# A change to a kernel

A Trainium2 kernel in raw Bass. Each change is traced through the code before it is run; then its result is given, and at the end why.

## The inputs

From the reference program:

~~~python
D_MODEL = 1024
BATCH = 1
SEQ = 1024
DEPTH = 2
CHUNK = 64
N_META = 16
Q_BLOCK = 128
A_HEADS = 4
A_DH = 64
A_DV = 2 * A_DH
A_QK = A_HEADS * 2 * A_DH
A_W = A_HEADS * A_DV
B_HEADS = 8
B_DH = 64
B_W = B_HEADS * B_DH
EVEN_W = A_W + B_W
EVEN_SPLITS = (A_QK, A_QK, A_W, A_W, B_W, B_W, B_W, B_W)
EVEN_IN = 2 * A_QK + 2 * A_W + 4 * B_W
C_HEADS = 8
C_NOPE = 128
C_ROPE = 64
C_DV = 128
C_QK = C_NOPE + C_ROPE
Q_LORA = 512
KV_LORA = 256
C_W = C_HEADS * C_DV
ODD_SPLITS = (Q_LORA, KV_LORA, C_ROPE, C_W)
ODD_IN = Q_LORA + KV_LORA + C_ROPE + C_W
ROPE_THETA = 10000.0
LN_EPS = 1e-5
RMS_EPS = 1e-6
ALPHA = (2.0 * DEPTH) ** 0.25
BETA = (8.0 * DEPTH) ** -0.25
N_EVEN = (DEPTH + 1) // 2
N_ODD = DEPTH // 2
kernel_name = "hybrid_diff_stickbreak_mla_streaming"
_drawn_inputs = setup_inputs
def setup_inputs(seed: int = 0) -> dict:
    key = jax.random.key(seed)
    k = jax.random.split(key, 18)
    n = jax.random.normal
    f32 = jnp.float32
    return {
        "x": n(k[0], (BATCH, SEQ, D_MODEL), f32),
        "meta": n(k[1], (N_META, D_MODEL), f32),
        "ln_g": 1.0 + 0.02 * n(k[2], (DEPTH, D_MODEL), f32),
        "ln_b": 0.02 * n(k[3], (DEPTH, D_MODEL), f32),
        "ev_w_in": n(k[4], (N_EVEN, D_MODEL, EVEN_IN), f32) * D_MODEL ** -0.5,
        "ev_w_out": n(k[5], (N_EVEN, EVEN_W, D_MODEL), f32) * (EVEN_W ** -0.5 * BETA),
        "ev_lam_q1": 0.1 * n(k[6], (N_EVEN, A_DH), f32),
        "ev_lam_k1": 0.1 * n(k[7], (N_EVEN, A_DH), f32),
        "ev_lam_q2": 0.1 * n(k[8], (N_EVEN, A_DH), f32),
        "ev_lam_k2": 0.1 * n(k[9], (N_EVEN, A_DH), f32),
        "ev_subln": 1.0 + 0.02 * n(k[10], (N_EVEN, A_DV), f32),
        "od_w_in": n(k[11], (N_ODD, D_MODEL, ODD_IN), f32) * D_MODEL ** -0.5,
        "od_q_norm": 1.0 + 0.02 * n(k[12], (N_ODD, Q_LORA), f32),
        "od_w_uq": n(k[13], (N_ODD, Q_LORA, C_HEADS * C_QK), f32) * Q_LORA ** -0.5,
        "od_kv_norm": 1.0 + 0.02 * n(k[14], (N_ODD, KV_LORA), f32),
        "od_w_ukv": n(k[15], (N_ODD, KV_LORA, C_HEADS * (C_NOPE + C_DV)), f32) * KV_LORA ** -0.5,
        "od_w_out": n(k[16], (N_ODD, C_W, D_MODEL), f32) * (C_W ** -0.5 * BETA),
    }
def setup_inputs(seed=0):
    import zlib
    import numpy as np
    out = dict(_drawn_inputs(seed))
    spreads = {}
    factors = {'meta': 4.227,
     'ev_lam_q1': 64.0,
     'ev_lam_k1': 6.28,
     'ev_lam_q2': 4.479,
     'ev_lam_k2': 8.0,
     'ev_subln': 8.0,
     'od_q_norm': 8.0,
     'od_w_uq': 2.98,
     'od_kv_norm': 8.0}
    for name, (base, spread) in spreads.items():
        noise = np.random.default_rng([zlib.crc32(name.encode()), seed]).standard_normal(out[name].shape)
        drawn = base * np.exp(spread * noise) if base else spread * noise
        out[name] = jnp.asarray(drawn.astype(out[name].dtype))
    for name, factor in factors.items():
        out[name] = (out[name] * factor).astype(out[name].dtype)
    return out
~~~

## The kernel

This version passes the check below. Parts that the changes do not touch are left out, as marked.

~~~python
import concourse.bass as bass
from concourse import mybir
from collections import namedtuple
from contextlib import ExitStack
import math
import numpy as np
F32 = mybir.dt.float32
F32R = mybir.dt.float32r
BF16 = mybir.dt.bfloat16
F16 = mybir.dt.float16
ALU = mybir.AluOpType
ACT = mybir.ActivationFunctionType
AX_X = mybir.AxisListType.X
META, SEQ, D = 16, 1024, 1024
TOK = META + SEQ
# ... lines 16 to 25 stand in the diff
SCALE192 = 192 ** -0.5
# ... lines 27 to 29 left out
QL_T, KVL_T = 4, 2
MASKED = -1.0e30
NRING = 3
SCORE_BANKS = ((2, 3, 4), (2, 3, 4))
TURN_BANKS = ((5, 6), (5, 6), (5, 6))
META_Q = NB
def keys_of(i):
    return META if i == META_Q else META + 128 * (i + 1)
def score_chunks(i):
# ... lines 39 to 42 left out
        return [(0, n // 2), (n // 2, n // 2)]
# ... lines 44 to 49 stand in the diff
    top = blocks[-1] + 1
# ... lines 51 to 60 left out
KT_OF = {"q0": KD, "k0": KD, "v0": KD, "g0": KD, "cq": KD, "ckv": KD, "kpe": KD, "g1": KD,
         "kn": KVL_T, "vn": KVL_T, "qn": QL_T, "qr": QL_T}
def proj(kind, u):
    return [("P", kind, u, c) for c in range(len(CHUNKS))]
def between(a, b):
    return [step for pair in zip(a, b) for step in pair]
def make_groups():
    groups, tsteps = [], []
# ... lines 69 to 78 left out
GROUPS, TSTEPS = make_groups()
# ... lines 80 to 87 left out
def chunk_of(i):
    q0, _ = query_cols(i)
    return next(c for c, (c0, w) in enumerate(CHUNKS) if q0 + 128 <= c0 + w)
# ... lines 91 to 93 left out
def queries(u, chunks):
    qn = proj("qn", u)[chunks]
# ... lines 96 to 104 stand in the diff
    left = []
    for n, (gate, (kind, c, j)) in enumerate(zip(gates, sums)):
# ... lines 107 to 116 left out
def in_attention(layer):
    if layer == 0:
        out = proj("q0", 0)[1:]
# ... lines 120 to 126 stand in the diff
        out += proj("kn", u) + proj("vn", u) + queries(u, slice(0, None))
    return out
BEFORE, WITHIN = [before_attention(n) for n in range(2)], [in_attention(n) for n in range(2)]
PROJ = [s for s in BEFORE[0] + WITHIN[0] + BEFORE[1] + WITHIN[1] if s[0] == "P"]
TILES = [[s[1:3] for s in BEFORE[n] + WITHIN[n] if s[0] == "P" and s[1] != "rms0" and s[3] == 0] for n in range(2)]
O_STEPS = [("O", 0, b) for b in [META_Q] + list(range(NB))] + [("O", 1, b) for b in range(NB)]
O_AT = {s: n for n, s in enumerate(O_STEPS)}
WEIGHTS = TILES[0] + [("y", n) for n in range(NB + 1)] + TILES[1] + [("y", n) for n in range(NB + 1, 2 * NB + 1)]
# ... lines 135 to 140 stand in the diff
TABLE_NS = 1283
NEAR = {"pe": 0, "act": 0, "dve": 0, "pool": 0, "sp": 0}
RANK = {"pe": "SXTVp", "act": "TSEYQPW", "dve": "PTSMCYFWO", "pool": "CDGQVWO", "sp": "FLO"}
# ... lines 144 to 146 left out
        self.lines, self.ended, self.turns, self.turned = {}, {}, [], {}
        self.free = dict.fromkeys(RANK, 0)
        self.order = {e: [] for e in RANK}
        self.banks = banks
    def put(self, engine, line, step, ns, after=(), tail=0, table=None):
        self.lines.setdefault((engine, line), []).append((step, ns, [k for k in after if k], tail, table))
# ... lines 153 to 194 left out
def weave(layer):
    L = Lines(len(TURN_BANKS[layer]), "exp" if layer else None)
    units = range(HEADS if layer else UNITS)
    groups = [g for u in units for g in unit_groups(layer, u)]
# ... lines 199 to 203 left out
        c0, w = CHUNKS[c]
# ... lines 205 to 217 left out
        _, t, m, c = s
        g, i, slot = TSTEPS[t]
        _, kind, u, head, _ = GROUPS[g]
        chunks = score_chunks(i)
        w = chunks[c][1]
        after = [freed(s_steps[n - len(banks)])] if n >= len(banks) else []
# ... lines 224 to 252 left out
    ring, stored = [], []
    for g in groups:
        _, kind, u, head, blocks = GROUPS[g]
        turns = turns_of(blocks)
        for k, tiles in enumerate(turns):
            n, cols = 0, 0
            wide = META if blocks == [META_Q] else 256
# ... lines 260 to 265 left out
            used = ("pe", ring[-NRING]) if len(ring) >= NRING else None
            L.put_turned(step, ("act", "T", step, 0.86 * cols + 60, [("pe", step), used], 100),
# ... lines 268 to 274 stand in the diff
        if kind == "B":
# ... lines 276 to 291 left out
        if kind == "A" and g == unit_groups(0, u)[-1]:
# ... lines 293 to 308 left out
            stored = [("sp", ("Y", unit_groups(layer, UNITS - 2)[-1]))]
# ... lines 310 to 318 left out
    for at, k in enumerate(WO_ORDER[layer]):
# ... lines 320 to 338 left out
    turn = {s: n for n, s in enumerate(within)}
    for s in within:
        _, kind, u, c = s
        c0, w = CHUNKS[c]
        before = [read(within[turn[s] - 2])] if turn[s] >= 2 else []
# ... lines 344 to 383 left out
        if kind in ("v0", "vn") and c == 2:
# ... lines 385 to 391 left out
            for k in range(3):
                v = ("VT", layer, u, k)
# ... lines 394 to 407 stand in the diff
    return L
def make_orders():
    order = {e: [] for e in RANK}
    def every(step, *engines):
        for e in engines or order:
            order[e].append(step)
    def projected(s):
# ... lines 415 to 420 stand in the diff
        if layer == 0:
# ... lines 422 to 432 left out
        for engine, steps in weave(layer).run().items():
            order[engine] += steps
    for s in O_STEPS[NB + 1:]:
        if s not in FILLS[1]:
            every(("OA", *s[1:]), "dve")
# ... lines 438 to 443 stand in the diff
TURN_BEFORE, TURN_BANK = {}, {}
# ... lines 445 to 509 left out
V_TILES = [[0, 1, 2], [3, 4, 5], [6, 7, 8]]
# ... lines 511 to 518 left out
def trunk_kernel(nc, ht, x, meta, w0, wo0, w1, wuq_n, wuq_r, wukv, wo1, lng, lnb, lam, subln,
                 qnorm, kvnorm, dist, masks, eyeb, rope, out):
    yd = nc.dram_tensor("y_scratch", (2, UNITS, 128, TOK), F32, kind="Internal").ap()
    gd = nc.dram_tensor("gate_scratch", (HEADS, 128, TOK), F32, kind="Internal").ap()
    hd = nc.dram_tensor("h1_scratch", (SEQ, D), F32, kind="Internal").ap()
    ctx = ExitStack()
    with ctx:
# ... lines 526 to 533 left out
        wsp = sb("wsp", [128, 2, 2, KD, 128], F32R)
        eye = sb("eye", [128, 128], F32)
        ones = sb("ones", [128, 128], F32)
# ... lines 537 to 539 left out
        small = sb("small", [128, 64], F32)
        lamv = sb("lamv", [128, 4, DH], F32)
        eps = sb("eps", [128, 2], F32)
        rmsg = sb("rmsg", [128, 8], F32)
        wok = big[:, :, :, 0:D]
# ... lines 545 to 552 left out
        otmp = sb("otmp", [64, 256], F32, st)
# ... lines 554 to 556 left out
        xin = sb("xin", [128, KD, TOK], F32, st2)
        st2.close()
        ring = sb("ring", [128, NRING, 2, 512], F32R, st)
# ... lines 560 to 576 left out
        gtmp = sb("gtmp", [128, 2, TOK], F32, st2)
# ... lines 578 to 585 left out
        gate1 = sb("gate1", [128, TOK], F32, st)
# ... lines 587 to 590 left out
        kpe = sb("kpe", [128, TOK], F32R, st)
# ... lines 592 to 598 left out
        sb("pad_to_ropet", [128, 4 * TOK - 2 * D + 4 * 9 * 128 + 3 * TOK + NRING * 1024 + 4 * TOK], F32, st)
# ... lines 600 to 612 stand in the diff
            tr_done tr_hi tr_lo pv_done o_tmp o_evac sq_done unit_done y_stored_0 y_stored_1
# ... lines 614 to 616 left out
        S = {n: sem(n) for n in names}
        def raw_out(layer, k):
            return pre[k // 2][:, k % 2, :] if layer == 0 and k < EARLY_WO else woraw[:, 1, k, 0:D]
        def out_bank(n, half):
            if n == NB:
                return bank[(4, 7)[half]]
            return bank[2 * ((n - (NB + 1) * (n > NB)) % 2) + half]
        def slot(name, n):
            return S[f"{name}_{n % 2}"]
# ... lines 626 to 657 left out
            return STORE_AT["Y", unit_groups(layer, UNITS - 2)[-1]]
# ... lines 659 to 662 left out
        def _(sp):
            def weights(upto):
                while issued[0] <= min(upto, len(WEIGHTS) - 1):
                    n = issued[0]
                    kind, u = WEIGHTS[n]
                    if n >= 2:
                        sp.wait_ge(S["w_ready"], n - 1)
                    if kind == "y":
                        _, layer, b = O_STEPS[u]
                        c0, _ = query_cols(b)
                        for k in (1, 0):
                            arrived(sp, "y_stored", last_store(layer) - k)
                        dst = wraw[:, n % 2, 0:(KD - 1) * 128].rearrange("p (k c) -> p k c", k=KD - 1)
                        src = yd[layer, 0:KD - 1, :, c0:c0 + 128].rearrange("u p c -> p u c")
                    else:
                        dst, src = wraw[:, n % 2, 0:KT_OF[kind] * 128], w_src(kind, u)
                    sp.dma_start(dst, src).then_inc(slot("w_raw", n), 16)
                    issued[0] += 1
            def out_weight(layer, k):
# ... lines 682 to 686 left out
                if layer and k == QL_T + KVL_T:
                    sp.wait_ge(S["y_done"], NB + 1)
# ... lines 689 to 691 left out
                    sp.wait_ge(S["proj_done"], (LAST1 if layer else LAST0) + 1)
# ... lines 693 to 701 stand in the diff
            sp.dma_start(lamv[:, :, :], lam).then_inc(S["consts"], 16)
# ... lines 703 to 709 stand in the diff
                if s[0] == "WL":
                    out_weight(*s[1:])
                if s[0] == "P":
                    if s == ("P", "cq", 0, 0):
                        sp.wait_ge(S["tr_lo"], T_TURN[("O", 0, NB - 1), 1] + 1)
                        all_arrived(sp, "h_stored", NB)
# ... lines 716 to 722 stand in the diff
                        sp.wait_ge(S["unit_done"], u + 1)
                        dst, src = yd[0, u], ot[:, :]
                    else:
# ... lines 726 to 729 left out
                        else:
                            sp.wait_ge(S["o_evac"], s[1] + 1)
                        dst, src = yd[layer, u, :, c0:c0 + w], bufs(layer)["ot"][:, c0:c0 + w]
                    sp.dma_start(dst, src).then_inc(slot("y_stored", STORE_AT[s]), 16)
                if s[0] == "L":
                    if s[1] == 0:
# ... lines 736 to 742 stand in the diff
                        sp.wait_ge(S["proj_evac"], PTURN["P", "qr", HEADS - 2, 2] + 1)
                    else:
                        sp.wait_ge(S["o_evac"], unit_groups(0, UNITS - 1)[-1] + 1)
# ... lines 746 to 766 left out
        def _(pool):
# ... lines 768 to 820 left out
            def clear_meta_values(layer):
# ... lines 822 to 827 left out
                for part in range(2):
                    ins = nc.gpsimd.tensor_scalar(bufs(layer)["vtok"][:, :, part, 0, :],
                                                  eye[:, :].unsqueeze(1).to_broadcast([128, 2, 128]), 0.0, 0.0,
                                                  ALU.mult, ALU.mult)
# ... lines 832 to 840 stand in the diff
                if y_parts[0]:
# ... lines 842 to 847 stand in the diff
                    pool.wait_ge(S["y_gated"], gated[0])
# ... lines 849 to 863 left out
                    pool.wait_ge(S["o_evac"], unit_groups(0, u - 2)[-1] + 1)
# ... lines 865 to 874 left out
            def gate_group(g):
                _, _, u, _, blocks = GROUPS[g]
                c0, w = group_cols(g)
                for i in blocks:
                    pool.wait_ge(S["proj_evac"], PTURN["P", "g0", u, chunk_of(i)] + 1)
                pool.wait_ge(S["o_evac"], g + 1)
                nc.gpsimd.tensor_tensor(ot[:, c0:c0 + w], ot[:, c0:c0 + w], gate[:, c0:c0 + w], ALU.mult)\
                    .then_inc(S["y_gated"], 1)
# ... lines 883 to 888 stand in the diff
            for s in ORDER["pool"]:
# ... lines 890 to 951 left out
# ... lines 952 to 960 stand in the diff
                c0, w = CHUNKS[c]
                if c == 0 and j == 0:
                    act.wait_ge(S["proj_evac"], last_turn(*(("cq", QL_T - 1) if kind == "ncq" else ("ckv", KVL_T - 1))) + 1)
                    act.wait_ge(S["proj_evac"], last_turn("kpe", 0) + 1)
# ... lines 965 to 968 left out
            def root(kind, c):
                src = bank[2 + c][:, 0:CHUNKS[c][1]]
                act.wait_ge(S["lat_sum"], LAT_SUM_AT[kind, c, LAT_TILES[kind] - 1] + 1)
                A(src, src, ACT.Sqrt, bias=eps[:, 0:1], scale=1.0 / (128 * lat[kind][1])).then_inc(S["lat_root"], 1)
            def evacuate(s):
                _, kind, u, c = s
# ... lines 975 to 981 stand in the diff
                if kind == "k0":
                    for m in range(2):
                        ins = A(kst[0:64, u % 2, m, cc], src[64 * m:64 * m + 64, 0:w], ACT.Copy)
                elif kind == "q0":
                    for m in range(2):
                        ins = A(qst[0:64, m, 0, cc], src[64 * m:64 * m + 64, 0:w], ACT.Copy, scale=q_scale(u))
                elif kind == "g0":
                    if c == 0 and u >= 1:
                        if u - 1 < A_UNITS:
                            act.wait_ge(S["proj_evac"], last_turn("rms0", u - 1) + 1)
                        else:
                            act.wait_ge(S["y_gated"], GATED[unit_groups(0, u - 1)[-1]])
                    if u < A_UNITS:
                        ins = A(gate[:, cc], src[:, 0:w], ACT.Tanh, scale=0.5)
                    else:
                        ins = A(gate[:, cc], src[:, 0:w], ACT.Sigmoid)
                elif kind == "g1":
                    if c == 0 and u >= 2:
                        arrived(act, "g_stored", u - 2)
                    ins = A(gtmp[:, u % 2, cc], src[:, 0:w], ACT.Sigmoid)
                elif kind in ("kpe", "qr"):
                    if s == ("P", "qr", 0, 0):
                        act.wait_ge(S["proj_evac"], turn)
                        act.wait_ge(S["lat_sum"], len(LAT_SUMS))
                    elif ROTATED[s] > 1:
                        act.wait_ge(S["proj_evac"], ROTATES[ROTATED[s] - 2] + 1)
                    for z in range(4):
                        a = 32 * (z ^ 1)
                        ins = A(rtmp[32 * z:32 * z + 32, 0, 0:w], src[a:a + 32, 0:w], ACT.Copy)
                elif kind == "kn":
                    ins = A(kh[:, u % 2, 0, cc], src[:, 0:w], ACT.Copy)
                elif kind == "qn":
                    ins = A(qh[:, 0, cc], src[:, 0:w], ACT.Copy)
                ins.then_inc(S["proj_hi"], 1)
# ... lines 1016 to 1073 left out
            def turned_weights(g, k):
# ... lines 1075 to 1080 left out
                A(R[0:rows, r % NRING, 0, 0:w], bank[T_BANK[t]][0:rows, 0:w], ACT.Copy).then_inc(S["tr_hi"], 1)
            def output(g):
                _, kind, _, _, blocks = GROUPS[g]
                if kind != "B":
                    return
# ... lines 1086 to 1092 stand in the diff
                rows = META if b == META_Q else 128
# ... lines 1094 to 1106 left out
            def turned_h(s):
                b = s[2]
                c0, w = query_cols(b)
                for k in range(2):
                    t = T_TURN[s, k]
                    act.wait_ge(S["tr_done"], t + 1)
# ... lines 1113 to 1129 stand in the diff
                    root(*s[1:])
# ... lines 1131 to 1143 left out
                    act.wait_ge(S["o_evac"], unit_groups(0, s[1])[-1] + 1)
# ... lines 1145 to 1162 left out
        def _(dve):
            V = nc.vector
# ... lines 1165 to 1169 left out
            def constants():
                dve.wait_ge(S["consts"], 16 * N_CONSTS)
                for j in range(2):
                    then(V.tensor_tensor_reduce(out=lamv[:, 2 * j, :], in0=lamv[:, 2 * j, :], in1=lamv[:, 2 * j + 1, :],
                                                scale=1.0, scalar=0.0, op0=ALU.mult, op1=ALU.add,
                                                accum_out=small[:, 62 + j:63 + j]))
                then(V.tensor_scalar(rmsg[:, 0:1], rmsg[:, 0:1], 0.5 * (1.0 - LAM_INIT), None, ALU.mult))
                V.tensor_scalar(rmsg[:, 7:8], rmsg[:, 0:1], 0.0, None, ALU.mult).then_inc(S["lam_exp"], 1)
            def negative_lambda():
                dve.wait_ge(S["act_step"], 1)
# ... lines 1180 to 1188 stand in the diff
                src = bank[TURN_BANK[s]][:, 0:w]
                dve.wait_ge(S["rope_in"], 16)
                V.tensor_tensor(rtmp[:, 1, 0:w], src, ropet[:, 0, cc], ALU.mult).then_inc(S["proj_read"], 1)
                then(V.tensor_tensor(rtmp[:, 0, 0:w], rtmp[:, 0, 0:w], ropet[:, 1, cc], ALU.mult))
                then(V.tensor_tensor(rtmp[:, 1, 0:w], rtmp[:, 0, 0:w], rtmp[:, 1, 0:w], ALU.add))
# ... lines 1194 to 1200 stand in the diff
                    dve.wait_ge(S["proj_done"], turn + 1)
# ... lines 1202 to 1228 left out
                    ins = V.tensor_copy(lraw[:, u + (QL_T if kind == "ckv" else 0), cc], src[:, 0:w])
# ... lines 1230 to 1312 left out
            def weights(t):
                g, i, slot = TSTEPS[t]
                layer, kind, u, head, _ = GROUPS[g]
                n = keys_of(i)
                rows = META if i == META_Q else 128
                st_ = lambda a, b: stat[0:rows, t % 4, a:b]
                P = bufs(layer)["pb"][0:rows, g % 2, slot, :]
                chunks = score_chunks(i)
                if kind != "C":
                    p_free(dve, g)
                if kind == "A":
                    dve.wait_ge(S["exp_done"], MAPS_DONE[t, 1])
                    then(V.reciprocal(st_(12, 14), st_(8, 10)))
                    V.tensor_scalar(P[:, 0:n], tb[0:rows, t % 2, 0, 0:n], st_(12, 13), None, ALU.mult)
                    then(V.tensor_scalar(st_(14, 15), st_(13, 14), small[0:rows, 59:60], None, ALU.mult))
                    V.scalar_tensor_tensor(out=P[:, 0:n], in0=tb[0:rows, t % 2, 1, 0:n], scalar=st_(14, 15), in1=P[:, 0:n],
                                           op0=ALU.mult, op1=ALU.add).then_inc(S["p_ready_dve"], 1)
                elif kind == "B":
                    dve.wait_ge(S["s_free_act"], S_FREED[S_CHUNK[t, 0, len(chunks) - 1]])
                    skip = tb[0:rows, t // 2 % 2, t % 2, 0:n]
                    V.tensor_tensor_scan(P[:, 0:n][:, ::-1], skip[:, ::-1], skip[:, ::-1], 1.0, ALU.mult, ALU.bypass)\
                        .then_inc(S["p_ready_dve"], 1)
                else:
                    dve.wait_ge(S["s_free_act"], S_FREED[S_CHUNK[t, 0, len(chunks) - 1]])
                    if len(chunks) > 1:
                        then(V.reduce_sum(st_(12, 13), st_(8, 8 + len(chunks)), AX_X))
                        V.reciprocal(st_(13, 14), st_(12, 13)).then_inc(S["inverted"], 1)
                    else:
                        V.reciprocal(st_(13, 14), st_(8, 9)).then_inc(S["inverted"], 1)
# ... lines 1342 to 1348 left out
            def output(g):
                layer, kind, u, head, blocks = GROUPS[g]
                B = bufs(layer)
                c0, w = group_cols(g)
                O = B["ot"]
                if kind == "A":
# ... lines 1355 to 1361 stand in the diff
                if kind == "B":
# ... lines 1363 to 1367 left out
                    dve.wait_ge(S["o_tmp"], B_GROUPS.index(g) + 1)
                    for i in blocks:
# ... lines 1370 to 1383 stand in the diff
                    .then_inc(S["wo_split_dve"], 1)
            def gated(s):
                u = s[1]
                dve.wait_ge(S["proj_evac"], last_turn("rms0", u) + 1)
# ... lines 1388 to 1429 left out
            def turned_h(s):
                b = s[2]
                c0, w = query_cols(b)
                for k in range(2):
                    t = T_TURN[s, k]
                    dve.wait_ge(S["tr_hi"], t + 1)
                    V.tensor_tensor(h1t[:, 1, 4 * k:4 * k + 4, c0:c0 + w],
# ... lines 1437 to 1448 stand in the diff
                    normalise(*s[1:])
# ... lines 1450 to 1467 left out
                elif s[0] == "O":
# ... lines 1469 to 1471 left out
                    last = s
                elif s[0] == "OT":
                    turned_h(last)
                    last = None
# ... lines 1476 to 1481 stand in the diff
                    if before[1] == "rms0":
# ... lines 1483 to 1487 left out
            def project(s):
# ... lines 1489 to 1495 stand in the diff
                if kind == "cq" and u == 0:
                    pe.wait_ge(S["tr_lo"], T_TURN[("O", 0, (c0 + w - 1 - META) // 128), 1] + 1)
                bank_free(s)
                if (kind, u, c) == ("cq", 0, 0):
                    pe.wait_ge(S["y_evac"], NB - 1)
                if (kind, u, c) == ("kn", 0, 0):
# ... lines 1502 to 1509 stand in the diff
                                 start=(k == 0 and a == 0 and b == 0), stop=last)
# ... lines 1511 to 1596 left out
            def product(g, k):
                layer, kind, u, head, blocks = GROUPS[g]
                B = bufs(layer)
                turns = turns_of(blocks)
# ... lines 1601 to 1608 stand in the diff
                    if part == 1:
                        pe.wait_ge(S["tr_lo"], t + 1)
                    at = 0
                    for tile in turns[k]:
                        wide = w_all if (tile == 0 or tile <= blocks[0] + 1) else 128
                        o0 = w_all - wide
# ... lines 1615 to 1617 left out
                            prods = [v[0:rows, u % 2, head, tile, :]]
# ... lines 1619 to 1625 stand in the diff
                ins.then_inc(S["pv_done"], 1)
            def out_block(s):
# ... lines 1628 to 1636 stand in the diff
                    pe.wait_ge(S["proj_evac"], (LAST1 if layer else LAST0) + 1)
                else:
# ... lines 1639 to 1655 stand in the diff
                rows = META if b == META_Q else 128
# ... lines 1657 to 1659 left out
                for k in range(2):
                    t = T_TURN[s, k]
                    pe.wait_ge(S["tr_lo"], T_BEFORE[t] + 1)
                    for j in range(4):
                        ins = nc.tensor.transpose(bank[T_BANK[t]][:, 128 * j:128 * j + rows],
# ... lines 1665 to 1670 stand in the diff
                if s[0] == "LP":
# ... lines 1672 to 1715 left out
    ht = h.T.reshape(KD, 128, TOK).transpose(1, 0, 2)
    w_in = a["ev_w_in"][0]
    part = {"A": [0, 512, 1024, 1536], "B": [2048, 2560, 3072, 3584]}
# ... lines 1719 to 1762 left out
~~~

## The check

Each version is built for the chip and then run in the instruction-level simulator with its race detector on. The run must end, and the outputs must be finite and agree with the reference within bounds. A version can fail by a data race, a semaphore race, a deadlock, NaN or inf, wrong values, a read of memory that it has not written, or a refusal by the build. The simulator fills memory that was never written with NaN and refuses most reads of bytes that still belong to an earlier tile. The race detector takes semaphore waits and drains, with what follows from them, as order. Queue order serves between TensorE's matmuls and transposes, except in the row-tile case below; on another engine it does not order a compute instruction's write after an earlier compute instruction's read, whatever the distance. It also counts as data races, when nothing orders them, two engines on one PSUM bank and 32-partition quadrant, reads included; two matmuls from different row tiles of one tiling mode into one bank and quadrant; and two Pool instructions in which different Q7 cores both read or both write the same 16 partitions, the cores being counted from each operand's start partition. A wait on an engine's compute instruction covers its earlier compute instructions. Most reads of SBUF or PSUM bytes last written under another tensor's name are refused, padding included.

## Change 1, to the kernel above

~~~diff
--- before.py
+++ after.py
@@ -16,10 +16,12 @@
 KD = D // 128
 CHUNK = 64
 CHUNKS = [(0, 352), (352, 344), (696, 344)]
-X_PIECES = [(k0, c0, w) for c0, w in CHUNKS for k0 in (0, KD // 2)]
+X_PIECES = [(0, 2, *CHUNKS[0]), (2, 2, *CHUNKS[0]), (4, 4, *CHUNKS[0])]
+X_PIECES += [(k0, 4, *chunk) for chunk in CHUNKS[1:] for k0 in (0, 4)]
 NB = SEQ // 128
 A_UNITS, B_UNITS, HEADS = 4, 4, 8
 UNITS = A_UNITS + B_UNITS
+X_FIRST = {(k0, c0): n for n, (k0, _, c0, _) in enumerate(X_PIECES)}
 DH = 64
 SCALE64 = DH ** -0.5
 SLOPES = [2.0 ** (-8.0 * (h + 1) / A_UNITS) for h in range(A_UNITS)]
@@ -44,6 +46,9 @@
     return list(CHUNKS)
 def query_cols(i):
     return (0, META) if i == META_Q else (META + 128 * i, 128)
+def proj_cols(s):
+    c0, w = CHUNKS[s[3]]
+    return (META, w - META) if s[1] in ("g1", "qn", "qr") and s[3] == 0 else (c0, w)
 def turns_of(blocks):
     if blocks == [META_Q]:
         return [[0]]
@@ -96,9 +101,10 @@
     return between(proj("qr", u)[chunks], qn) if u % 2 == 0 else qn
 def before_attention(layer):
     if layer == 0:
-        return proj("k0", 0) + proj("v0", 0) + proj("q0", 0)[:1]
+        return proj("k0", 0) + proj("v0", 0)[:2] + proj("q0", 0)[:1] + proj("v0", 0)[2:]
     out = [("P", "cq", j, c) for j, c in ((0, 0), (0, 1), (1, 0), (1, 1), (0, 2), (1, 2))]
-    out += [s for j in range(2, QL_T) for s in proj("cq", j)] + proj("kpe", 0) + [s for j in range(KVL_T) for s in proj("ckv", j)]
+    out += [s for j in range(2, QL_T) for s in proj("cq", j)]
+    out += between(proj("kpe", 0), proj("ckv", 0)) + [s for j in range(1, KVL_T) for s in proj("ckv", j)]
     gates = [step for h in range(HEADS) for step in proj("g1", h)]
     sums = [(kind, c, j) for kind, c in LAT_NORMS for j in range(LAT_TILES[kind])]
     out += [("LS", *s) for s in sums[:2]]
@@ -120,7 +126,8 @@
         for u in range(UNITS):
             k, v, q = (proj(kind, u + 1) if u + 1 < UNITS else [] for kind in ("k0", "v0", "q0"))
             norm = proj("rms0", u - 1) if 1 <= u <= A_UNITS else []
-            out += k + v[:1] + norm[:2] + v[1:2] + norm[2:] + v[2:] + proj("g0", u) + q if u < A_UNITS else k[:1] + norm + proj("g0", u) + k[1:] + v + q
+            g = proj("g0", u)
+            out += k + v[:1] + norm[:2] + v[1:2] + norm[2:] + v[2:] + proj("g0", u) + q if u < A_UNITS else k[:1] + norm + g[:1] + k[1:] + g[1:] + v + q
         return out
     out = queries(0, slice(0, None)) + proj("vn", 0)
     for u in range(1, HEADS):
@@ -135,6 +142,7 @@
 WEIGHT_AT = {s: n for n, s in enumerate(WEIGHTS)}
 STATIONARY = WEIGHTS
 WO_ORDER = [list(range(KD)), [6, 7, 4, 5, 0, 1, 2, 3]]
+OUT_TILES = [[k for k in order if k < KD - 1] + [KD - 1] for order in WO_ORDER]
 EARLY_WO = 4
 FILLS = [O_STEPS[:2], O_STEPS[NB + 1:NB + 1 + 2]]
 WO_OWNER = [["dve" if k in (1,2,) else "pool" for k in range(KD)], ["dve" if k % 3 == 1 else "pool" for k in range(KD)]]
@@ -268,7 +276,7 @@
                          ("dve", "T", step, 1.08 * cols + 60, [("act", step)], 90))
             x = ("X", g, k)
             L.put("pe", "X", x, (2 if kind == "B" else 3) * 0.46 * cols + 20 * n,
-                  [("dve", ("T", g, k)), ("dve", ("Y", g - 1)) if k == 0 and g > groups[0] else None], 170)
+                  [("dve", ("T", g, k)), ("dve", ("Y", g - 2)) if k == 0 and g - 2 >= groups[0] else None], 170)
             ring.append(x)
         y = ("Y", g)
         over = ("dve", ("Y", g - 1)) if g > groups[0] else None
@@ -394,14 +402,14 @@
                 L.put("pe", "V", v, 330, [ready], 170)
                 L.put_turned(v, ("act", "T", v, 430, [("pe", v), gone], 100), ("dve", "T", v, 480, [("act", v)], 90))
     o_ready = [("pool", ("V", WEIGHT_AT["y", O_AT[first_o]])), evacuated(within[-1])]
-    o_ready += [(WO_OWNER[layer][k], ("WO", layer, k)) for k in range(KD)]
+    split = [(WO_OWNER[layer][k], ("WO", layer, k)) for k in OUT_TILES[layer]]
     for n, o in enumerate(FILLS[layer]):
         if n:
             o_ready = [("pool", ("V", WEIGHT_AT["y", O_AT[o]])), *[freed(x) for x in s_steps[-3:]]]
         if n > 1:
             o_ready.append(("dve", ("OA", *FILLS[layer][n - 2][1:])))
         for j in range(6 * KD):
-            L.put("pe", "p", o if j == 6 * KD - 1 else (*o, j), 232, o_ready, 170)
+            L.put("pe", "p", o if j == 6 * KD - 1 else (*o, j), 232, o_ready + [split[j // 6]], 170)
         if layer:
             L.put("sp", "O", o, 200, [last_score(HEADS - 2, 2), ("pool", ("V", n0))], 5000)
             L.put("dve", "O", ("OA", *o[1:]), 2700, [("pe", o), ("sp", o)], 90)
@@ -415,6 +423,11 @@
         if s[0] == "P" and s[1] != "rms0" and s[3] == 0:
             n = WEIGHT_AT[s[1:3]]
             every(("LW", n + 2), "sp")
+        if s == ("P", "q0", 0, 0):
+            every(s)
+            every(("W", n + 1), "pool")
+            return
+        if s[0] == "P" and s[1] != "rms0" and s[3] == 0:
             every(("W", n + 1), "pool")
         every(s)
     for layer in range(2):
@@ -438,6 +451,8 @@
         every(s, *[e for e in order if e not in ("pe", "sp") or s not in FILLS[1]])
     return order
 ORDER = make_orders()
+WO_AT = {(n, k): [s for s in ORDER[WO_OWNER[n][k]] if s[0] == "WO"].index(("WO", n, k)) + 1
+         for n in range(2) for k in range(KD)}
 PTURN = {s: n for n, s in enumerate(PROJ)}
 N_CONSTS = 7
 SLOT = {s: n % 2 for n, s in enumerate(STATIONARY)}
@@ -600,13 +615,14 @@
         lngb1 = sb("lngb1", [128, 2, D], F32, st)
         st.close()
         bank = [ctx.enter_context(nc.psum_tensor(f"bank{n}", [128, 512], F32)) for n in range(8)]
-        PO = bank[7]
+        def outputs(g):
+            return bank[7][:, 256 * (g % 2):256 * (g % 2) + 256]
         lat = {"ncq": (0, QL_T, 1), "nckv": (QL_T, KVL_T, 1 + QL_T)}
         L0T = dict(ring=ring, pb=pb, vtok=vtok, vt=vt, gate=gate, ot=ot)
         L1T = dict(ring=ring1, pb=pb1, vtok=vtok1, vt=vt1, gate=gate1, ot=ot1)
         def bufs(layer):
             return L1T if layer else L0T
-        names = """consts const_pool x_in_0 x_in_1 x_in_2 x_in_3 x_in_4 x_in_5 x_hi x_split
+        names = """consts const_pool x_in_0 x_in_1 x_in_2 x_in_3 x_in_4 x_in_5 x_in_6 x_hi x_split
             w_raw_0 w_raw_1 w_ready y_split wo_hi wo_split_pool wo_split_dve
             wo_in_0 wo_in_1 wo_in_2 wo_in_3 wo_in_4 wo_in_5 wo_in_6 wo_in_7 proj_done proj_hi proj_evac proj_read rms_log rms_inverse q_copied lat_sq lat_sum lat_root lat_norm lat_split
             s_done s_free_dve s_free_act max_ready exp_done inverted v_cleared v_stepped y_gated p_ready_dve p_ready_pool
@@ -693,9 +709,11 @@
                 sp.dma_start(raw_out(layer, k), (wo1 if layer else wo0)[:, k, :]).then_inc(S[f"wo_in_{k}"], 16)
             issued = [0]
             weights(0)
-            for n, (k0, c0, w) in enumerate(X_PIECES):
-                sp.dma_start(xin[:, k0:k0 + KD // 2, c0:c0 + w], ht[:, k0:k0 + KD // 2, c0:c0 + w])\
+            for n, (k0, kn, c0, w) in enumerate(X_PIECES):
+                sp.dma_start(xin[:, k0:k0 + kn, c0:c0 + w], ht[:, k0:k0 + kn, c0:c0 + w])\
                     .then_inc(S[f"x_in_{n}"], 16)
+                if n == 4:
+                    weights(1)
             sp.dma_start(eyebf[:, :], eyeb).then_inc(S["consts"], 16)
             sp.dma_start(mask[:, :, :], masks).then_inc(S["consts"], 16)
             sp.dma_start(distt[:, :], dist).then_inc(S["consts"], 16)
@@ -703,7 +721,6 @@
             sp.dma_start(rmsg[:, 0:1], subln).then_inc(S["consts"], 16)
             sp.dma_start(rmsg[:, 1:5], qnorm).then_inc(S["consts"], 16)
             sp.dma_start(rmsg[:, 5:7], kvnorm).then_inc(S["consts"], 16)
-            weights(1)
             for s in ORDER["sp"]:
                 if s[0] == "LW":
                     weights(s[1])
@@ -716,7 +733,7 @@
                         sp.dma_start(ropet[:, :, :], rope).then_inc(S["rope_in"], 16)
                     if s[1] == "g1" and s[3] == len(CHUNKS) - 1:
                         sp.wait_ge(S["proj_evac"], PTURN[s] + 1)
-                        sp.dma_start(gd[s[2]], gtmp[:, s[2] % 2, :]).then_inc(slot("g_stored", s[2]), 16)
+                        sp.dma_start(gd[s[2], :, META:TOK], gtmp[:, s[2] % 2, META:TOK]).then_inc(slot("g_stored", s[2]), 16)
                 if s in STORE_AT:
                     if s[0] == "F":
                         u = s[1]
@@ -736,7 +753,7 @@
                         all_arrived(sp, "g_stored", HEADS)
                     else:
                         sp.wait_ge(S["o_evac"], unit_groups(1, s[1] - 1)[-1] + 1)
-                    sp.dma_start(gate1[:, :], gd[s[1]]).then_inc(S["g_loaded"], 16)
+                    sp.dma_start(gate1[:, META:TOK], gd[s[1], :, META:TOK]).then_inc(S["g_loaded"], 16)
                 if s[0] == "O" and O_AT[s] in (0, NB + 1):
                     layer = s[1]
                     if layer:
@@ -832,9 +849,10 @@
                     if part == 0:
                         pool.wait_ge(S["pool_step"], tick(ins))
                 ins.then_inc(S["v_cleared"], 1)
+                cleared[0] = layer + 1
             def copy_queries(s):
                 _, kind, u, c = s
-                c0, w = CHUNKS[c]
+                c0, w = proj_cols(s)
                 cc = slice(c0, c0 + w)
                 pool.wait_ge(S["proj_evac"], PTURN[s] + 1)
                 pool.wait_ge(S["w_ready"], ready_[0])
@@ -842,6 +860,8 @@
                     pool.wait_ge(S["y_split"], y_parts[0])
                 if split_out[0]:
                     pool.wait_ge(S["wo_split_pool"], split_out[0])
+                if cleared[0]:
+                    pool.wait_ge(S["v_cleared"], cleared[0])
                 if weighted[0]:
                     pool.wait_ge(S["p_ready_pool"], weighted[0])
                 if gated[0]:
@@ -883,6 +903,7 @@
                 gated[0] = GATED[g]
             split_, ready_, y_parts = [0], [0], [0]
             gated = [0]
+            cleared = [0]
             weighted = [0]
             split_out = [0]
             split_weights(0)
@@ -952,9 +973,11 @@
         def _(act):
             A = nc.scalar.activation
             def split_x():
-                for n, (k0, c0, w) in enumerate(X_PIECES):
+                for n, (k0, kn, c0, w) in enumerate(X_PIECES):
+                    if n == len(X_PIECES) - 2:
+                        evacuate(PROJ[0])
                     act.wait_ge(S[f"x_in_{n}"], 16)
-                    ks = slice(k0, k0 + KD // 2)
+                    ks = slice(k0, k0 + kn)
                     A(big[:, 0, ks, c0:c0 + w], xin[:, ks, c0:c0 + w], ACT.Copy).then_inc(S["x_hi"], 1)
             def square(kind, c, j):
                 t0, nt, _ = lat[kind]
@@ -975,7 +998,7 @@
                 if kind in NO_HI + ("rms0",):
                     return
                 turn = PTURN[s]
-                c0, w = CHUNKS[c]
+                c0, w = proj_cols(s)
                 cc = slice(c0, c0 + w)
                 src = bank[TURN_BANK[s]]
                 act.wait_ge(S["proj_done"], turn + 1)
@@ -1086,7 +1109,7 @@
                 w = META if blocks == [META_Q] else 256
                 act.wait_ge(S["pv_done"], RING[g, len(turns_of(blocks)) - 1] + 1)
                 act.wait_ge(S["o_evac"], g)
-                A(otmp[:, 0:w], PO[64:128, 0:w], ACT.Copy).then_inc(S["o_tmp"], 1)
+                A(otmp[:, 0:w], outputs(g)[64:128, 0:w], ACT.Copy).then_inc(S["o_tmp"], 1)
             def norm_block(s):
                 _, layer, b = s
                 n = O_AT[s]
@@ -1113,17 +1136,19 @@
                     A(h1t[:, 0, 4 * k:4 * k + 4, c0:c0 + w],
                       bank[T_BANK[t]][:, :].rearrange("p (j c) -> p j c", j=4)[:, :, 0:w], ACT.Copy).then_inc(S["tr_hi"], 1)
             act.wait_ge(S["const_pool"], 4)
+            A(small[:, 57:58], eps[:, 0:1], ACT.Copy)
             split_x()
-            act.wait_ge(S["lam_exp"], 1)
-            A(small[:, 60:62], small[:, 62:64], ACT.Exp).then_inc(S["act_step"], 1)
             last = None
             for s in ORDER["act"]:
                 if s[0] == "R":
                     mean_log(s[1:])
                 elif s[0] == "P" and s[1] == "rms0":
                     inverse_root(s[2])
-                elif s[0] == "P":
+                elif s[0] == "P" and s != PROJ[0]:
                     evacuate(s)
+                    if s == ("P", "k0", 0, 2):
+                        act.wait_ge(S["lam_exp"], 1)
+                        A(small[:, 60:62], small[:, 62:64], ACT.Exp).then_inc(S["act_step"], 1)
                 elif s[0] == "LS":
                     square(*s[1:])
                 elif s[0] == "LQ":
@@ -1180,9 +1205,11 @@
                 then(V.tensor_tensor(small[:, 58:59], small[:, 61:62], small[:, 60:61], ALU.subtract))
                 then(V.tensor_scalar(small[:, 59:60], small[:, 58:59], -LAM_INIT, None, ALU.add))
             def split_x():
-                for n, (k0, c0, w) in enumerate(X_PIECES):
+                for n, (k0, kn, c0, w) in enumerate(X_PIECES):
+                    if n == len(X_PIECES) - 2:
+                        evacuate(PROJ[0])
                     dve.wait_ge(S["x_hi"], n + 1)
-                    ks = slice(k0, k0 + KD // 2)
+                    ks = slice(k0, k0 + kn)
                     V.tensor_tensor(big[:, 1, ks, c0:c0 + w], xin[:, ks, c0:c0 + w], lo_hi(big[:, 0, ks, c0:c0 + w]),
                                     ALU.subtract).then_inc(S["x_split"], 1)
             def rotate(s, cc, w):
@@ -1194,7 +1221,7 @@
             def evacuate(s):
                 _, kind, u, c = s
                 turn = PTURN[s]
-                c0, w = CHUNKS[c]
+                c0, w = proj_cols(s)
                 cc = slice(c0, c0 + w)
                 src = bank[TURN_BANK[s]]
                 if kind in NO_HI + ("rms0",):
@@ -1355,7 +1382,7 @@
                     if u >= 1 and g == unit_groups(0, u)[0]:
                         arrived(dve, "y_stored", STORE_AT["F", u - 1])
                     dve.wait_ge(S["pv_done"], RING[g, len(turns_of(blocks)) - 1] + 1)
-                    V.tensor_copy(O[:, c0:c0 + w], PO[:, 0:w]).then_inc(S["o_evac"], 1)
+                    V.tensor_copy(O[:, c0:c0 + w], outputs(g)[:, 0:w]).then_inc(S["o_evac"], 1)
                     return
                 if kind == "C":
                     arrived(dve, "y_stored", STORE_AT["Y", g - 4] if u == HEADS - 1 else STORE_AT["Y", g] - 2)
@@ -1370,14 +1397,14 @@
                         q0, rows_ = query_cols(i)
                         at = slice(q0 - c0, q0 - c0 + (META if i == META_Q else 128))
                         last = 0 if i == META_Q else i + 1
-                        ins = V.scalar_tensor_tensor(out=O[rows, c0 + at.start:c0 + at.stop], in0=PO[0:64, at],
+                        ins = V.scalar_tensor_tensor(out=O[rows, c0 + at.start:c0 + at.stop], in0=outputs(g)[0:64, at],
                                                      scalar=vlast[:, u % 2, head, last:last + 1], in1=otmp[:, at],
                                                      op0=ALU.add, op1=ALU.add)
                     ins.then_inc(S["o_evac"], 1)
                 else:
                     dve.wait_ge(S["g_loaded"], 16 * (u + 1))
                     dve.wait_ge(S["pv_done"], RING[g, len(turns_of(blocks)) - 1] + 1)
-                    V.tensor_tensor(O[:, c0:c0 + w], PO[:, 0:w], gate1[:, c0:c0 + w], ALU.mult).then_inc(S["o_evac"], 1)
+                    V.tensor_tensor(O[:, c0:c0 + w], outputs(g)[:, 0:w], gate1[:, c0:c0 + w], ALU.mult).then_inc(S["o_evac"], 1)
             def out_weight(layer, k):
                 dve.wait_ge(S["wo_hi"], KD * layer + WO_ORDER[layer].index(k) + 1)
                 V.tensor_tensor(wok[:, 1, k, :], raw_out(layer, k), lo_hi(wok[:, 0, k, :]), ALU.subtract)\
@@ -1437,12 +1464,14 @@
                                     bank[T_BANK[t]][:, :].rearrange("p (j c) -> p j c", j=4)[:, :, 0:w],
                                     lo_hi(h1t[:, 0, 4 * k:4 * k + 4, c0:c0 + w]), ALU.subtract).then_inc(S["tr_lo"], 1)
             split_x()
-            constants()
-            negative_lambda()
             last = None
             for s in ORDER["dve"]:
-                if s[0] == "P":
+                if s[0] == "P" and s != PROJ[0]:
                     evacuate(s)
+                    if s == ("P", "k0", 0, 1):
+                        constants()
+                    if s == ("P", "v0", 0, 0):
+                        negative_lambda()
                 elif s[0] == "LR":
                     invert_root(*s[1:])
                 elif s[0] == "LM":
@@ -1476,6 +1505,10 @@
         @block.tensor
         def _(pe):
             mm = nc.tensor.matmul
+            def start_clock():
+                pe.wait_ge(S["const_pool"], 4)
+                for _ in range(10):
+                    mm(bank[7][:, 0:128], ones[:, :], eye[:, :], start=True, stop=True)
             def bank_free(s):
                 if TURN_BEFORE[s] is not None:
                     before = PROJ[TURN_BEFORE[s]]
@@ -1489,7 +1522,7 @@
                 _, kind, u, c = s
                 turn = PTURN[s]
                 kt = KT_OF[kind]
-                c0, w = CHUNKS[c]
+                c0, w = proj_cols(s)
                 rhs, k0 = rhs_of(kind)
                 if c == 0:
                     pe.wait_ge(S["w_ready"], WEIGHT_AT[kind, u] + 1)
@@ -1502,8 +1535,8 @@
                     pe.wait_ge(S["lat_split"], 2 * len(CHUNKS))
                 dst = bank[TURN_BANK[s]][:, 0:w]
                 for k in range(kt):
-                    if turn < len(CHUNKS) and k % (KD // 2) == 0:
-                        pe.wait_ge(S["x_split"], 2 * turn + k // (KD // 2) + 1)
+                    if turn < len(CHUNKS) and (k, c0) in X_FIRST:
+                        pe.wait_ge(S["x_split"], X_FIRST[k, c0] + 1)
                     for a, b in ((0, 0), (0, 1), (1, 0)):
                         last = k == kt - 1 and a == 1
                         ins = mm(dst, wsp[:, SLOT[kind, u], a, k, :], rhs[:, b, k0 + k, c0:c0 + w],
@@ -1601,8 +1634,8 @@
                 w_all = META if blocks == [META_Q] else 256
                 t, r = T_TURN[g, k], RING[g, k]
                 pe.wait_ge(S["tr_hi"], t + 1)
-                if k == 0 and g >= 1:
-                    pe.wait_ge(S["o_evac"], g)
+                if k == 0 and g >= 2:
+                    pe.wait_ge(S["o_evac"], g - 1)
                 if k == 0 and g == unit_groups(layer, u)[0]:
                     pe.wait_ge(S["tr_lo"], T_TURN["VT", layer, u, 2] + 1)
                 for part in (0, 1):
@@ -1619,7 +1652,7 @@
                         else:
                             prods = [v[0:rows, u % 2, a, tile, :] for a in ((0,) if part else (0, 1))]
                         for j, l in enumerate(prods):
-                            ins = mm(PO[:, o0:o0 + wide], l, B["ring"][0:rows, r % NRING, part, at:at + wide],
+                            ins = mm(outputs(g)[:, o0:o0 + wide], l, B["ring"][0:rows, r % NRING, part, at:at + wide],
                                      start=(k == 0 and tile == turns[0][0] and part == 0 and j == 0),
                                      stop=(k == len(turns) - 1 and tile == turns[k][-1] and part == 1))
                         at += wide
@@ -1628,9 +1661,6 @@
                 _, layer, b = s[:3]
                 n = O_AT[s[:3]]
                 pe.wait_ge(S["w_ready"], WEIGHT_AT["y", n] + 1)
-                if n in (0, NB + 1):
-                    for owner in ("pool", "dve"):
-                        pe.wait_ge(S["wo_split_" + owner], sum(own.count(owner) for own in WO_OWNER[:layer + 1]))
                 if n > (NB + 1) * layer + 1:
                     pe.wait_ge(S["y_evac"], n - 1)
                 elif n in (0, NB + 1):
@@ -1639,17 +1669,21 @@
                     for b_ in (-1, -2, -3):
                         x_ = len(S_OWNER) + b_ if layer else S_CHUNK[FIRST_C, 0, 0] + b_
                         pe.wait_ge(S["s_free_" + S_OWNER[x_]], S_FREED[x_])
-                for half in range(2):
-                    dst = out_bank(n, half)
-                    for k in range(KD):
-                        for a, c in ((0, 0), (0, 1), (1, 0)):
-                            last = half == 1 and k == KD - 1 and a == 1
-                            ins = mm(dst[:, :], wsp[:, SLOT["y", n], a, k, :], wok[:, c, k, 512 * half:512 * half + 512],
-                                     start=(k == 0 and a == 0 and c == 0), stop=(k == KD - 1 and a == 1))
-                            if last:
-                                ins.then_inc(S["y_done"], 1)
-                            else:
-                                yield
+                tiles = OUT_TILES[layer]
+                turns = [(half, k) for k in tiles for half in range(2)] if s[:3] in FILLS[layer] else \
+                    [(half, k) for half in range(2) for k in tiles]
+                for half, k in turns:
+                    if n in (0, NB + 1) and half == 0:
+                        pe.wait_ge(S["wo_split_" + WO_OWNER[layer][k]], WO_AT[layer, k])
+                    for a, c in ((0, 0), (0, 1), (1, 0)):
+                        last = half == 1 and k == tiles[-1] and a == 1
+                        ins = mm(out_bank(n, half)[:, :], wsp[:, SLOT["y", n], a, k, :],
+                                 wok[:, c, k, 512 * half:512 * half + 512],
+                                 start=(k == tiles[0] and a == 0 and c == 0), stop=(k == tiles[-1] and a == 1))
+                        if last:
+                            ins.then_inc(S["y_done"], 1)
+                        else:
+                            yield
             def turn_h(s):
                 _, layer, b = s
                 n = O_AT[s]
@@ -1665,6 +1699,7 @@
                                                   res[0:rows, n % 2, 128 * (4 * k + j):128 * (4 * k + j) + 128],
                                                   eye[0:rows, 0:rows])
                     ins.then_inc(S["tr_done"], 1)
+            start_clock()
             waiting = []
             ahead = None
             for s in ORDER["pe"]:
~~~

### Trace

1. The hunks, in the diff's order.
- `X_PIECES` grows from 6 to 7 pieces, and `X_FIRST` maps (k0, c0) to a piece.
- `proj_cols` drops the 16 meta columns from chunk 0 of g1, qn and qr.
- `before_attention` and `in_attention` are reordered: v0/q0, kpe/ckv, g0/k0.
- `OUT_TILES`, `WO_AT`: out-weight splits are waited for per k.
- `weave`: the X step depends on `("Y", g - 2)`; filler steps depend on `split[j // 6]`.
- `make_orders`: W(n+1) follows the q0 step on Pool.
- `PO = bank[7]` becomes `outputs(g)`, the 256-column half g%2 of bank 7. `x_in_6` is added.
- SP: x loads by piece, `weights(1)` after piece 4, `gd` and `gate1` limited to META:TOK.
- Pool: `copy_queries` uses `proj_cols` and waits on `v_cleared`.
- ACT: copy into `small[:,57:58]`, `evacuate(PROJ[0])` inside `split_x`, lambda Exp moved. DVE: the same evacuation, `constants` and `negative_lambda` moved.
- PE: `start_clock` writes bank 7, projections use `proj_cols`, `product` waits for `o_evac >= g - 1`, `out_block` loops over (half, k).

2. x pieces. The list is (0,2),(2,2),(4,4) on chunk 0, then two pieces of four per later chunk: numbers 0 to 6, seven semaphores, seven names. At turn 0, k=0, 2 and 4 wait for x_split 1, 2 and 3. At turn 1, k=0 and 4 wait for 4 and 5; at turn 2, for 6 and 7. k=2 at c0=352 is not a key, and piece 3 covers k 0 to 3. Every k is covered.

3. Can the early evacuation deadlock? ACT and DVE pause at n=5, after five pieces. `PROJ[0]` is k0, unit 0, chunk 0 and of the x pieces needs only x_split 3, which both engines have already served. PE signals `proj_done` after that, ACT gives `proj_hi`, and DVE follows. The later loops skip it with `s != PROJ[0]`. `weights(1)` has n=1 and hence no `w_ready` wait. No cycle appears.

4. Lambda. DVE runs `constants` after k0 chunk 1 and increments `lam_exp`. ACT evacuates k0 chunk 2, waits for `lam_exp` 1, runs Exp and increments `act_step`. DVE evacuates k0 chunk 2 and v0 chunk 0, then waits for `act_step` 1. ACT's half of k0 chunk 2 precedes its wait, so both sides advance. All seven constant DMAs are issued before SP enters its order loop. `small[:,57:58]` lies beside 58 and 59 and overlaps neither; other users of column 57 are not in the printed lines.

5. v0/q0 order. Weight tiles are k0=0, v0=1, q0=2, in slots 0, 1, 0. q0 chunk 0 overwrites k0's slot after k0 has ended. Ahead of q0, W(3) would find v0's slot still in use, with v0 chunk 2 outstanding. It now follows q0 on Pool, and PE's v0 chunk 2 needs nothing from W(3). The guard inside `split_weights` is left out, so its release wait cannot be checked here. No cycle is visible.

6. `proj_cols`. Chunk 0 of g1, qn and qr is (16, 336). PE writes bank columns 0:336 from rhs columns 16:352, and ACT, DVE and Pool use the same pair. `gtmp` META:TOK is stored and `gate1` META:TOK is loaded. The C output reads `gate1[:, c0:c0 + w]`. Layer 1 has `O_STEPS` only for blocks 0 to NB-1, so META_Q is not needed there. The columns written and read match.

7. `out_block`. For block 0, which is in FILLS, turns go k-major: 8 k × 2 halves × 3 = 48 matmuls, equal to `6 * KD`. The wait at half 0 precedes both halves of that k. `WO_AT` counts the owner's steps over both layers, as the cumulative semaphore does. The split instruction waited on `wo_hi`, so the high part is ordered too. Each half has its own bank, so the start on `tiles[0]` clears nothing belonging to the other half.

8. `start_clock`. Ten fp32 matmuls of ones by eye go into bank 7, columns 0:128, after `const_pool` 4. TensorE may write PSUM and both operands are SBUF. The Pool lines behind count 4 are left out. Later product matmuls are in PE order after these, and the first uses start=True.

9. Accumulation bits in the halves. Group g=1's start clears `has_written` over the whole 2 KiB bank, including group 0's half. The Trainium skill's PSUM page says the bits are cleared, not the data. Group 0's last matmul has been issued by then, and matmuls complete in program order. The values survive, provided no two groups' products interleave.

10. Is the bank itself safe? The writer is `mm(outputs(g)[:, o0:o0 + wide], ...)` under:
`if k == 0 and g >= 2: pe.wait_ge(S["o_evac"], g - 1)`
The reader is `V.tensor_copy(O[:, c0:c0 + w], outputs(g)[:, 0:w]).then_inc(S["o_evac"], 1)`.
- g=1: there is no `o_evac` wait. PE writes bank 7 columns 256:512 while DVE may read group 0 from columns 0:16.
- g=2: the wait is for 1, so group 0 is evacuated. Group 1's read at 256:512 may be live while PE writes 0:256.
- Middle g=20: the wait is for 19, groups 0 to 18; group 19's read is not covered.
- Last g: the same, one group short.
The columns are disjoint, but bank and quadrants are identical. The PSUM page says the guard must be by bank × quadrant, not address, and disjoint columns still collide.

11. Does another wait order that read? Before part 0 PE waits for `tr_hi >= t + 1`, which ACT increments after copying the turned weights. In an A group ACT never waits for DVE's output copy. `tr_lo`, which DVE increments, is waited for at t+1 only in part 1, after the part 0 matmuls have written. The transpose's `T_BEFORE` wait names an earlier turn, which can precede Y(g-1) on DVE. The vt wait occurs only at a unit's first group. The `weave` edit removes Y(g-1) from X(g,0)'s dependencies, so the schedule is free to put the product first. DVE's `pv_done` wait orders the read after group g-1's last product, not before group g's first.

12. B groups are worse. ACT also reads `outputs(g)[64:128, 0:w]` after `pv_done`, and DVE reads `outputs(g)[0:64, at]`. PE's next-group matmul writes all 128 partitions of the same bank. The removed wait used to cover both, since DVE's read follows `o_tmp`. The C output multiplies from the same bank under the same shortened wait.

13. Some groups may be ordered by chance through DVE work placed after Y(g-1); the exact orders are left out. For every group to be covered, each X(g,0) would need such a chain before part 0, and the relaxed dependency aims at the opposite. Steps 2 to 9 show no earlier hang or wrong value. The forecast is a data race on bank 7 between PE's products of group g and the DVE or ACT read of group g-1, met in layer 0's first groups.

Verdict before the run: it fails with a data race (chance of passing: 6 in 100).

### Result

The version failed with a data race.

~~~text
PsumBankConflict: PSUM bank conflict (core 0): PE WRITE(bank7) and the earlier DVE READ(bank7) both use PSUM bank 7, partitions 0-31, and nothing orders them: the earlier instruction is DVE instruction #346 and engine PE is only synchronized with DVE instructions through #345.
Prior Instruction I-4704 : DVE TensorCopy wait:S[pv_done]>=18 out=[dt.float32@ot_set+16:[[1040, 128], [1, 256]]] in=[dt.float32@bank7_set:[[512, 128], [1, 256]]]  update:S[o_evac]++1
Current Instruction I-9121 :  PE Matmult wait:S[o_evac]>=6 out=[dt.float32@bank7_set+256:[[512, 128], [1, 256]]] in=[dt.float32r@ring_set:[[3072, 128], [1, 256]], dt.float32r@vtok_set+2304:[[4608, 128], [1, 128]]] start_tensor_calc=True stop_tensor_calc=False tile_size=(128, 128) tile_position=(0, 0) 
~~~

## Trying a fix

Steps 10 and 11 found this fault. PE's wait `o_evac` >= 6 is `g - 1` for group 7, writing bank 7 from column 256; DVE instruction #346 reads group 6, while PE is ordered only through #345. A repair must wait for `g` evacuations, and `weave` must schedule by `("Y", g - 1)` again.

~~~diff
--- before.py
+++ after.py
@@ -277,5 +277,5 @@
             x = ("X", g, k)
             L.put("pe", "X", x, (2 if kind == "B" else 3) * 0.46 * cols + 20 * n,
-                  [("dve", ("T", g, k)), ("dve", ("Y", g - 2)) if k == 0 and g - 2 >= groups[0] else None], 170)
+                  [("dve", ("T", g, k)), ("dve", ("Y", g - 1)) if k == 0 and g > groups[0] else None], 170)
             ring.append(x)
         y = ("Y", g)
@@ -1635,6 +1635,6 @@
                 t, r = T_TURN[g, k], RING[g, k]
                 pe.wait_ge(S["tr_hi"], t + 1)
-                if k == 0 and g >= 2:
-                    pe.wait_ge(S["o_evac"], g - 1)
+                if k == 0 and g >= 1:
+                    pe.wait_ge(S["o_evac"], g)
                 if k == 0 and g == unit_groups(layer, u)[0]:
                     pe.wait_ge(S["tr_lo"], T_TURN["VT", layer, u, 2] + 1)
~~~

Every group's first product now follows the DVE read of the previous group, and in B groups the ACT read before it through `o_tmp`. Groups of kinds A, B and C share this wait. Restoring the `weave` edge keeps the PE order from placing a product before work that DVE needs ahead of that evacuation, so a deadlock is unlikely. The reordered projections and the k-major `out_block` may still hide a later fault behind left-out lines. Chance of passing: 75 in 100.

The patched version passed the check.

The patched version passed, so the run bears out the wait and the `weave` edge together; neither hunk was tested alone, nor was it run on a chip. The wait cures the race. It gives up the overlap of a group's first product with the previous output read, so the column halves gain nothing. "`weave` must schedule by" and "must wait" are too strong: the edge only plans order, and another bank would also separate the groups.

## Why change 1 failed

The deciding rule is in the PSUM page of the Trainium skill: order is needed per bank and 32-partition quadrant, not per address. Before the change, every product from group 1 on waited for `o_evac` >= `g`, which covered the previous group's read in the bank that all groups shared.

A trn2 chip would be harmed if the two overlap in time: the page measured TensorE writes against VectorE reads at disjoint columns as `PSUM_COLLISION`, with mostly wrong data read. This kernel was not run on one.

The trace in hindsight. Step 10 decided it: same bank and quadrants, and a wait one group short. Step 11 rightly saw that the turn waits need not cover the read. Its "never" is too wide: the ACT loop also holds `act.wait_ge(S["o_evac"], unit_groups(0, s[1])[-1] + 1)`, a wait for DVE's copy of a unit's last group, which leaves the reported pair unordered.

Step 13 is loose in "met in layer 0's first groups": the reported pair is groups 6 and 7, with the `vtok_set+2304` operand pointing at the second half, so likely unit 1. Other recounts hold: 8 × 2 × 3 = 48 matmuls, seven x pieces, (16, 336).

Step 12's ACT read was not reported; the patched version restores the wait that covers it. Steps 4, 5, 8 and 13 left points resting on omitted lines. The patched version keeps the changes of steps 2 to 8, so the check accepts them.

To carry over. When an accumulator is double-buffered as two column halves of one PSUM bank and the evacuation wait is relaxed by one group, check whether the previous group's read and the next group's matmul share a bank and quadrant with nothing else ordering them; disjoint columns do not separate them. The same holds for any two engines on one bank and quadrant.
